# A change to a kernel

A Trainium2 kernel in raw Bass for eight cores. Each change is traced through the code before it is run; then its result is given, and at the end why.

## The inputs

From the reference program:

~~~python
D_MODEL = 1024
BATCH = 8
SEQ = 2048
DEPTH = 2
DEC_BATCH = 128
DEC_SEQ = 4
PAST_LEN = 16384
D_PLE = 256
EPS = 1e-6
A_GROUPS = 4
D_A = D_MODEL // 2
A_CH = D_A // A_GROUPS
CHUNK = 128
D_B = D_MODEL // 2
CONV_W = 3
C_GROUPS = 4
D_C = D_MODEL // 2
C_CH = D_C // C_GROUPS
POOL_WINDOWS = (2, 4, 8, 16)
MAX_WIN = 16
N_BRANCH = 3
SPLITS = (D_A, 2 * D_A, 2 * D_A + D_B, 2 * D_A + 2 * D_B, 2 * D_A + 3 * D_B, 2 * D_A + 3 * D_B + D_C)
D_IN_TOTAL = 2 * D_A + 3 * D_B + D_C + N_BRANCH * D_MODEL
D_FF = 2816
def setup_inputs(seed: int = 0) -> dict:
    key = jax.random.key(seed)
    ks = iter(jax.random.split(key, 48))
    def nrm(shape, scale):
        return jax.random.normal(next(ks), shape, jnp.float32) * scale
    def gain(shape):
        return 1.0 + nrm(shape, 0.05)
    L = DEPTH
    return {
        'x_prompt': nrm((BATCH, SEQ, D_MODEL), 1.0),
        'x_sample': nrm((DEC_BATCH, DEC_SEQ, D_MODEL), 1.0),
        'state_conv': nrm((L, DEC_BATCH, CONV_W - 1, D_B), 1.0),
        'state_pool': nrm((L, DEC_BATCH, MAX_WIN - 1, D_C), 1.0),
        'p_prompt': nrm((L, BATCH, SEQ, D_PLE), 1.0),
        'p_sample': nrm((L, DEC_BATCH, DEC_SEQ, D_PLE), 1.0),
        'g_ffn1': gain((L, D_MODEL)),
        'w_ffn1_up': nrm((L, D_MODEL, 2 * D_FF), D_MODEL ** -0.5),
        'w_ffn1_down': nrm((L, D_FF, D_MODEL), D_FF ** -0.5),
        'g_mix': gain((L, D_MODEL)),
        'w_in': nrm((L, D_MODEL, D_IN_TOTAL), D_MODEL ** -0.5),
        'a_ln_g': gain((L, D_A)),
        'a_ln_b': nrm((L, D_A), 0.02),
        'a_ws': nrm((L, A_GROUPS, CHUNK, CHUNK), 0.5 * CHUNK ** -0.5),
        'a_bs': 1.0 + nrm((L, A_GROUPS, CHUNK), 0.1),
        'a_out': nrm((L, D_A, D_MODEL), D_A ** -0.5),
        'b_conv': nrm((L, CONV_W, D_B), CONV_W ** -0.5),
        'b_out': nrm((L, D_B, D_MODEL), D_B ** -0.5),
        'c_w': nrm((L, C_GROUPS, C_CH, C_CH), C_CH ** -0.5),
        'c_scale': 1.0 + nrm((L, D_C), 0.1),
        'c_out': nrm((L, D_C, D_MODEL), D_C ** -0.5),
        'w_o': nrm((L, D_MODEL, D_MODEL), D_MODEL ** -0.5),
        'g_ffn2': gain((L, D_MODEL)),
        'w_ffn2_up': nrm((L, D_MODEL, 2 * D_FF), D_MODEL ** -0.5),
        'w_ffn2_down': nrm((L, D_FF, D_MODEL), D_FF ** -0.5),
        'g_ple': gain((L, D_MODEL)),
        'w_ple_gate': nrm((L, D_MODEL, D_MODEL), D_MODEL ** -0.5),
        'w_ple_proj': nrm((L, D_PLE, D_MODEL), D_PLE ** -0.5),
        'g_final': gain((D_MODEL,)),
    }
~~~

## The kernel

This version passes the check below. Parts that the changes do not touch are left out, as marked.

~~~python
import numpy as np
from contextlib import ExitStack
import concourse.bass as bass
import concourse.mybir as mybir
from concourse.bass_utils import run_bass_kernel_spmd
F32 = mybir.dt.float32
BF16 = mybir.dt.bfloat16
AF = mybir.ActivationFunctionType
ALU = mybir.AluOpType
L = 2
D = 1024
DFF = 2816
NF = DFF // 128
DIN = 6144
EPS = 1e-6
NUNIT = 20
UNIT = 1024
NTA = 3
NV = 56
TT = 1088
HEAD = 4
TAIL = 3
LAGS = {"down": (0, 1), "wo": (0, 2), "ple": (1, 3)}
APPLIES = {"down": 8, "wo": 2, "ple": 2, "up": 4, "u": 8, "xc": 8}
G_FFN1, G_MIX, G_FFN2, G_PLE, C_SCALE, B_CONV, LN_G, LN_B = 0, 8, 16, 24, 32, 36, 48, 52
MERGED = [4, 5, 6, 7, 16, 17, 18, 19]
BRANCHES = (1, 2, 0)
BRANCH_ROW = (0, 8, 12)
RSTDX_ENDS = [(4, 8), (8, 9)]
GROUPS = [[(0, 512), (512, 512)], [(0, 384), (384, 384), (768, 320)]]
PARTS = [[[("p", 0, 512)]] * 2, [[("p", 0, 384)]] * 2 + [[("p", 0, 256), ("s", 256, 64)]]]
BLOCKS = [[[0, 1, 2, 3], [4, 5, 6, 7]], [[0, 1, 2], [3, 4, 5], [6, 7, 8]]]
NBLK = [8, 9]
def group_of(t, i):
    return next(g for g, b in enumerate(BLOCKS[t]) if i in b)
def block(i):
    return i * 128, (64 if i == 8 else 128)
class Tally:
    def __init__(self):
        self.sems, self.value, self.after, self.make = {}, {}, {}, None
    def restart(self):
        self.value = {}
    def sem(self, name):
        if name not in self.sems:
            self.sems[name] = self.make(name)
        return self.sems[name]
    def tick(self, name, *key, by=1):
        self.value[name] = self.value.get(name, 0) + by
        self.after[name, key] = self.value[name]
        return self.sem(name), by
    def land(self, name, *key):
        return self.tick(name, *key, by=16)
    def done(self, name, *key):
        return self.sem(name), self.after.get((name, key), 1)
class Ring:
    def __init__(self):
        self.turn, self.held, self.at = 0, {}, {}
    def take(self, among, key, freed_by):
        i = among[self.turn % len(among)]
        self.turn += 1
        self.at[key] = (i, self.held.get(i))
        self.held[i] = freed_by
class CountingWalk:
    def matmul(self, *a, **k):
        return self
# ... lines 66 to 68 left out
    def __init__(self, e):
        self.e, self.seen = e, {}
    def wait_ge(self, sem, n):
        if self.seen.get(sem.num, 0) < n:
            self.seen[sem.num] = n
            self.e.wait_ge(sem, n)
def build_nc():
    nc = bass.Bass("TRN2", target_bir_lowering=False)
    def din(name, shape):
        return nc.dram_tensor(name, list(shape), F32, kind="ExternalInput").ap()
    def dout(name, shape):
        return nc.dram_tensor(name, list(shape), F32, kind="ExternalOutput").ap()
    x_d = din("xT", [8, 128, 2112])
# ... lines 82 to 97 left out
    T = Tally()
    tick, land, done = T.tick, T.land, T.done
    banks_ring, ringA, ringB, ringX, ringR, ringS, ringQ = (Ring() for _ in range(7))
    bank_at, tmpA_at, tmpB_at, xcb_at, rstd_at, stat_at, sq0_at = (r.at for r in (banks_ring, ringA, ringB, ringX, ringR, ringS, ringQ))
    ringX.held[0] = ("bd_cast",)
    slabs, unit_of, sent = {}, {}, []
    def plan_slabs(t, l):
        def ffn(w):
            for f in range(NF):
                slabs["up", t, l, w, f] = [(w_up[w][l, o, f], 8, 128) for o in range(2)]
            for d in range(8):
                slabs["down", t, l, w, d] = [(w_dn[w][l, d, :, a * 128:b * 128], b - a, 128) for a, b in ((0, 8), (8, 16), (16, NF))]
# ... lines 110 to 137 left out
    def send():
        while len(sent) < len(parts):
            n = len(sent)
            if n >= NUNIT and parts[n - NUNIT][0] not in last_use:
                return
            sent.append(parts[n])
            steps.append(("load", parts[n], last_use[parts[n - NUNIT][0]] if n >= NUNIT else None))
    def free_slab(key, event):
        last_use[key] = event
        send()
    def schedule():
        squares, sums, applies, late, jobs = [], [], [], [], []
        age = [0]
        def add(*step):
            steps.append(step)
        def item(*step):
            steps.append(step)
            age[0] += 1
            while squares and squares[0][0] <= age[0]:
                add("sq", *squares.pop(0)[1])
            while sums and sums[0][0] <= age[0]:
                stat()
            rate = APPLIES.get(step[0], 0)
            if step[0] == "ple" and applies and step[1] == 1 and applies[0][1] % 2:
                rate = 1
            if step[0] == "up" and not applies:
                for _ in range(min(len(late), 2)):
                    apply(late)
                    if not late:
                        for c in range(8):
# ... lines 168 to 171 left out
                for job in jobs.pop(0):
                    run_job(*job)
        def stat():
            t, n, d, g = sums.pop(0)[1]
            while any(entry[1] == (t, n, d, g) for entry in squares):
                add("sq", *squares.pop(0)[1])
            if (t, n, g) not in stat_at:
                ringS.take((6,) if (t, n) == (0, 8) else (6, 7), (t, n, g), ("ln", t, n, g))
            add("stat", t, n, d, g)
            if d == 7:
                scale(t, n, g)
        def scale(t, n, g):
            ringR.take((4 + g,) if (t, n) == (0, 8) else range(4), (t, n, g), ("apply", t, n, g, 7))
            add("rstd", t, n, g)
            for c in range(8):
                (late if (t, n) == (0, 8) else applies).append((t, n, g, c))
        def apply(queue):
            t, n, g, c = queue.pop(0)
            add("apply", t, n, g, c)
            if n == 8 and c % 2:
                add("yout", t, g, c // 2)
        def need(t, n, g):
            while any(entry[1][:2] == (t, n) and entry[1][3] == g for entry in sums):
                stat()
            while (t, n, g, 7) in applies:
                apply(applies)
            assert (t, n, g) in rstd_at
        def after_x(kind, t, n, d, g):
            sq_lag, sum_lag = LAGS[kind]
            if kind == "down" and g == len(GROUPS[t]) - 1:
                sum_lag = 2
            sums.append((age[0] + sum_lag, (t, n, d, g)))
            if n % 2 and d == 0:
                if g < 2:
                    ringB.take([g], ("sumsq", t, n, g), ("sqadd", t, n, 7, g))
                else:
                    ringX.take([0], ("sumsq", t, n, g), ("sqadd", t, n, 7, g))
            elif n % 2:
                ringA.take(range(NTA), ("sqf", t, n, d, g), ("sqadd", t, n, d, g))
            if sq_lag:
                squares.append((age[0] + sq_lag, (t, n, d, g)))
            else:
                add("sq", t, n, d, g)
        def bank(key, freed_by):
            banks_ring.take(free_banks, key, freed_by)
        def run_job(what, *k):
            if what == "sq0":
                ringQ.take(range(4), k, ("stat0",) + k)
                if k[2] == 0:
                    ringS.take((7,) if k[0] else (6, 7), (k[0], 0, k[1]), ("ln", k[0], 0, k[1]))
                add("sq0", *k)
            elif what == "rstd0":
                scale(k[0], 0, k[1])
            elif what == "biases":
                bank(("wsum", 0), ("biasmat", 0))
                bank(("wsum", 1), ("biasmat", 1))
                bank(("bdsum",), ("biassmat",))
                add("biases")
            else:
                add(what, *k)
        def first_norm(what, t, g, *chunks):
            return [(what, t, g, c) for c in chunks]
        add("setup")
        for q in range(4):
            add("xload", 0, q)
        add("vecs")
# ... lines 238 to 253 left out
        for t in range(2):
            G = GROUPS[t]
            ng = len(G)
            grp = range(ng)
            def ffn(l, w, t=t, ng=ng, grp=grp):
                n = 4 * l + 2 * w
                def up(f, g):
                    k = (t, l, w, f, g)
                    bank(("up_g",) + k, ("silu",) + k)
                    bank(("up_u",) + k, ("act",) + k)
                    ringA.take(range(NTA), ("silu",) + k, ("act",) + k)
                    need(t, n, g)
                    item("up", *k)
# ... lines 267 to 274 left out
                        add("state_in", l)
                    for g in grp:
                        up(f, g)
                    free_slab(("up", t, l, w, f), ("up_u", t, l, w, f, ng - 1))
                if w == 0:
                    add("pload", t, l)
                def down(d, g):
                    k = (t, l, w, d, g)
                    bank(("down",) + k, ("res",) + k)
                    item("down", *k)
                    after_x("down", t, n + 1, d, g)
                for d in range(8 - TAIL):
                    for g in grp:
# ... lines 288 to 296 left out
                def pc():
                    k = pcs_due.pop(0)
                    bank(("pc",) + k, ("pcs",) + k)
                    add("pc", *k)
# ... lines 301 to 326 left out
                def sgate():
                    k = sg_due.pop(0)
                    bank(("sg",) + k, ("sgb",) + k)
                    ringB.take(range(2), ("sgb",) + k, ("sgmul",) + k)
                    add("sgate", *k)
# ... lines 332 to 379 left out
                        after_x("wo", t, 4 * l + 2, d, g)
                        if g == ng - 1:
                            free_slab(("wo", t, l, d), ("wo", t, l, d, g))
            def ple(l, t=t, ng=ng, grp=grp):
                for g in grp:
                    need(t, 4 * l + 3, g)
                    for d in range(8):
                        k = (t, l, d, g)
                        bank(("pg",) + k, ("psig",) + k)
                        bank(("pp",) + k, ("pmul",) + k)
                        ringA.take(range(NTA), ("psig",) + k, ("pmul",) + k)
                        ringB.take(range(2), ("pmul",) + k, ("padd",) + k)
                        item("ple", *k)
                        after_x("ple", t, 4 * l + 4, d, g)
                        if g == ng - 1:
                            free_slab(("pg", t, l, d), ("pg",) + k)
                            if d % 4 == 3:
                                free_slab(("pp", t, l, d // 4), ("pp",) + k)
            for l in range(L):
                ffn(l, 0)
                mixer(l)
                ffn(l, 1)
                if l == L - 1:
                    assert not jobs
                    if t == 0:
                        for c in range(8):
                            add("xstage", c)
                        jobs += [[], [], first_norm("sq0", 1, 0, 0)]
                        jobs += [first_norm("stat0", 1, 0, c - 1) + first_norm("sq0", 1, 0, c) for c in range(1, 8)]
                        jobs += [first_norm("stat0", 1, 0, 7) + [("rstd0", 1, 0)]]
                        for g in (1, 2):
                            jobs += [first_norm("sq0", 1, g, 0, 1)]
                            jobs += [first_norm("stat0", 1, g, c - 2, c - 1) + first_norm("sq0", 1, g, c, c + 1) for c in (2, 4, 6)]
                            jobs += [first_norm("stat0", 1, g, 6, 7) + [("rstd0", 1, g)]]
                ple(l)
        while sums:
            stat()
        while applies:
            apply(applies)
    schedule()
    assert len(sent) == len(parts)
    with ExitStack() as es:
        def sb(name, shape, dt=F32):
            return es.enter_context(nc.sbuf_tensor("sb_" + name, list(shape), dt))
        xT = sb("xT", [128, 8, TT])
        hT = sb("hT", [128, 8, TT], BF16)
        R = sb("R", [128, 22, TT], BF16)
# ... lines 427 to 430 left out
        rstd = [sb(f"rstd{i}", [128, 512]) for i in range(6)]
        cinp = sb("cinp", [128, 2 + 1024])
        cins = sb("cins", [128, 4, 96])
        xcb = [sb(f"xcb{i}", [128, 15 + 512]) for i in range(3)]
        xcs = sb("xcs", [128, 4, 304])
# ... lines 436 to 440 left out
        ones_bf = sb("ones_bf", [128, 128], BF16)
# ... lines 442 to 450 left out
        banks = [es.enter_context(nc.psum_tensor(f"bank{i}", [128, 512], F32)) for i in range(8)]
        T.make = lambda name: es.enter_context(nc.semaphore("s_" + name))
# ... lines 453 to 457 left out
        def slab_views(key):
            return [units[unit_of[key, q]][:, 0:kc * c].rearrange("p (k c) -> p k c", c=c) for q, (_, kc, c) in enumerate(slabs[key])]
        def part_in(key, q):
            return done(f"unit{unit_of[key, q]}", key, q)
        def v_block(i):
            return R[:64, 20, 0:512] if i == 8 else v_rows[:, i * 512:(i + 1) * 512]
        def vcol(l, off, c):
            o = l * NV + off + c
            return vec_sb[:, o:o + 1]
        def gain_col(n, c):
            if n == 8:
                return vec_sb[:, L * NV + c:L * NV + c + 1]
            return vcol(n // 4, (G_FFN1, G_MIX, G_FFN2, G_PLE)[n % 4], c)
        def cols(t, g):
            c0, n = GROUPS[t][g]
            return c0, n, slice(c0, c0 + n)
        def stat_bank(t, nn, g):
            return banks[stat_at[t, nn, g][0]]
        def x_rows(c):
            return R[:, 4 + 2 * c:6 + 2 * c, :].rearrange("p a t -> p (a t)").bitcast(F32)
        def x_of(t, nn, c, cs):
            return x_rows(c)[:, cs] if (t, nn) == (1, 0) else xT[:, c, cs]
        def sq0_rows(key, n):
            o = sq0_at[key][0] * 512
            return R[:, 20:22, :].rearrange("p a t -> p (a t)")[:, o:o + n]
        def square(t, g, d):
            c0, n = GROUPS[t][g]
            if t:
                return R[:, d, c0:c0 + n]
            if g == 0:
                return R[:, d // 2, (d % 2) * 512:(d % 2) * 512 + 512]
            rows = (cinp[:, :] if d < 4 else xcs[:, :, :].rearrange("p a t -> p (a t)")).bitcast(BF16)
            return rows[:, (d % 4) * 512:(d % 4) * 512 + 512]
        def sum_rows(t, nn, g):
            if g < 2:
                i, freed = tmpB_at["sumsq", t, nn, g]
                return tmpB[i], freed
            i, freed = xcb_at["sumsq", t, nn, g]
            return xcb[i], freed
        def sqf_rows(*key):
            i, freed = tmpA_at[("sqf",) + key]
            return tmpA[i], freed
        def conv_runs(t, l, j, g):
            c0 = GROUPS[t][g][0]
            return [(cinp, 2 + c0 + o, 1, o, m) if what == "p" else (cins[:, j, :], 32, 16, o, m) for what, o, m in PARTS[t][g]]
        def tensor_program(e):
            w = Waits(e)
            def take(*key):
                b, freed = bank_at[key]
                if freed:
                    w.wait_ge(*done(*freed))
                return banks[b]
            def chain(out, pairs, each=None):
                last = None
                for i, (lt, rh) in enumerate(pairs):
                    if each:
                        w.wait_ge(*done(*each(i)))
                    last = e.matmul(out, lt, rh, start=(i == 0), stop=(i == len(pairs) - 1))
                return last
            def weights(*key):
                for q in range(len(slabs[key])):
                    w.wait_ge(*part_in(key, q))
                return slab_views(key)
            def take_stat(t, nn, g):
                freed = stat_at[t, nn, g][1]
                if freed:
                    w.wait_ge(*done(*freed))
                return stat_bank(t, nn, g)
            def from_h(t, nn, g, b, wt, cs, m):
                pairs = [(wt[:, kk, 0:m], hT[:, kk, cs]) for kk in range(8)]
                return chain(b, pairs, lambda kk: ("apply", t, nn, g, kk))
            for st in steps:
                kind, k = st[0], st[1:]
                if kind == "stat0":
                    t, g, c = k
                    n = cols(t, g)[1]
                    w.wait_ge(*done("consts"))
                    w.wait_ge(*done("sq0", *k))
                    e.matmul(take_stat(t, 0, g)[:, :n], ones_bf[:], sq0_rows(k, n), start=(c == 0), stop=(c == 7)).then_inc(*tick("stat0", *k))
                elif kind == "biases":
                    w.wait_ge(*done("bd_cast"))
                    for l in range(L):
                        b = take("wsum", l)
                        e.matmul(b[:, :], ones_bf[:], wsT_b[:, 4 * l:4 * l + 4, :], start=True, stop=True).then_inc(*tick("wsum", l))
                    b = take("bdsum")
                    e.matmul(b[:, :], ones_bf[0:64, :], bd_b[:, :, :], start=True, stop=True).then_inc(*tick("bdsum"))
                elif kind == "stat":
                    t, nn, d, g = k
                    c0, n, cs = cols(t, g)
                    if nn % 2:
                        if d == 7:
                            w.wait_ge(*done("sqadd", t, nn, d, g))
                            e.matmul(take_stat(t, nn, g)[:, :n], ones_bf[:], hT[:, 7, cs], start=True, stop=True).then_inc(*tick("stat", t, nn, g))
                        continue
                    w.wait_ge(*done("sq", t, nn, d, g))
                    src = square(t, g, d) if nn == 8 else (R if nn % 4 == 0 else hT)[:, d, cs]
                    last = e.matmul(take_stat(t, nn, g)[:, :n], ones_bf[:], src, start=(d == 0), stop=(d == 7))
                    if d == 7:
                        last.then_inc(*tick("stat", t, nn, g))
                elif kind == "up":
                    t, l, wh, f, g = k
# ... lines 559 to 563 left out
                    b = take("up_u", *k)
                    from_h(t, nn, g, b[:, :n], wu, cs, 128).then_inc(*tick("up_u", *k))
                elif kind == "down":
                    t, l, wh, d, g = k
# ... lines 568 to 578 left out
                elif kind == "v":
# ... lines 580 to 582 left out
                    b = take("v", *k)
                    chain(b[:m, :], [(hT[:, kk, t0:t0 + m], wv[kk // 2][:, kk % 2, :]) for kk in range(8)]).then_inc(*tick("v", *k))
                elif kind == "conv":
                    t, l, j, g = k
                    c0, n, cs = cols(t, g)
                    for wt, what in zip(weights("conv", t, l, j), ("cg", "xb", "bg")):
                        b = take(what, *k)
                        from_h(t, 4 * l + 1, g, b[:, :n], wt, cs, 128).then_inc(*tick(what, *k))
                elif kind == "pc":
                    t, l, j, g = k
# ... lines 593 to 595 left out
                    b = take("pc", *k)
                    e.matmul(b[:, :n], cw_b[:, l, j, :], R[:, 16 + j, cs], start=True, stop=True).then_inc(*tick("pc", *k))
                elif kind == "sgate":
                    t, l, j, g = k
# ... lines 600 to 639 left out
        def scalar_program(e):
            w = Waits(e)
            def tmpA_for(*key):
                i, freed = tmpA_at[key]
                if freed:
                    w.wait_ge(*done(*freed))
                return tmpA[i]
            def bank_of(*key):
                w.wait_ge(*done(*key))
                return banks[bank_at[key][0]]
            for st in steps:
                kind, k = st[0], st[1:]
                if kind == "sq0":
                    t, g, c = k
                    c0, n, cs = cols(t, g)
                    freed = sq0_at[k][1]
                    if freed:
                        w.wait_ge(*done(*freed))
                    w.wait_ge(*(done("xst%d" % c, c) if t else done("xin%d%d" % (g, c // 2), g, c // 2)))
                    e.activation(out=sq0_rows(k, n), in_=x_of(t, 0, c, cs), func=AF.Square).then_inc(*tick("sq0", *k))
                elif kind == "sq":
                    t, nn, d, g = k
                    c0, n, cs = cols(t, g)
                    if nn % 2:
                        w.wait_ge(*done("res", t, nn // 4, (nn % 4) // 2, d, g))
                    elif nn % 4:
# ... lines 666 to 675 left out
                    else:
                        dst = (R if nn % 4 == 0 else hT)[:, d, cs]
                    e.activation(out=dst, in_=xT[:, d, cs], func=AF.Square).then_inc(*tick("sq", *k))
                elif kind == "rstd":
                    t, nn, g = k
                    c0, n, cs = cols(t, g)
                    i, freed = rstd_at[k]
                    w.wait_ge(*done("consts"))
                    e.activation(out=scr[:, 0:1], in_=epsb[:, 0:1], func=AF.Ln)
                    if freed:
                        w.wait_ge(*done(*freed))
                    w.wait_ge(*(done("stat", t, nn, g) if nn else done("stat0", t, g, 7)))
                    e.activation(out=rstd[i][:, :n], in_=stat_bank(t, nn, g)[:, :n], func=AF.Ln, bias=epsb[:, 0:1], scale=1.0).then_inc(*tick("ln", *k))
                    w.wait_ge(*done("ln", *k))
                    e.activation(out=rstd[i][:, :n], in_=rstd[i][:, :n], func=AF.Exp, scale=-0.5).then_inc(*tick("rstd", *k))
                elif kind == "up":
                    n = cols(k[0], k[4])[1]
                    src = bank_of("up_g", *k)
                    e.activation(out=tmpA_for("silu", *k)[:, :n], in_=src[:, :n], func=AF.Silu).then_inc(*tick("silu", *k))
                elif kind == "u":
                    t, l, j, g = k
                    c0, n, cs = cols(t, g)
                    src = bank_of("u", *k)
                    e.activation(out=R[:, j, cs], in_=src[:, :n], func=AF.Gelu_apprx_tanh).then_inc(*tick("ugelu", *k))
                elif kind == "v":
                    t, l, i = k
# ... lines 702 to 704 left out
                    if i == 8 and l:
                        w.wait_ge(*done("va_out", l - 1))
                    e.activation(out=dst, in_=src[:m, :], func=AF.Gelu_apprx_tanh, accum_out=vstat[:m, i, 0:1]).then_inc(*tick("vgelu", *k))
                    w.wait_ge(*done("vgelu", *k))
                    e.activation(out=tmpA_for("vsq", *k)[:m, :], in_=dst, func=AF.Square, accum_out=vstat[:m, i, 1:2]).then_inc(*tick("vsq", *k))
                elif kind == "vstats":
                    w.wait_ge(*done("vvar", *k))
                    e.activation(out=vstat[:, :, 7], in_=vstat[:, :, 4], func=AF.Ln).then_inc(*tick("vln", *k))
                    w.wait_ge(*done("vln", *k))
                    e.activation(out=vstat[:, :, 5], in_=vstat[:, :, 7], func=AF.Exp, scale=-0.5).then_inc(*tick("vexp", *k))
                elif kind == "vn":
                    t, l, i = k
                    _, m = block(i)
                    w.wait_ge(*done("vnmr", t, l))
                    src = vg_s[:, :] if i == 8 else v_block(i)
                    e.activation(out=v_block(i), in_=src, func=AF.Identity, scale=vstat[:m, i, 5:6], bias=vstat[:m, i, 6:7]).then_inc(*tick("vn", *k))
                    if i == 8:
                        w.wait_ge(*done("vn", *k))
                        e.activation(out=vg_s[:, :], in_=vg_s[:, :], func=AF.Identity, scale=vstat[:m, i, 5:6], bias=vstat[:m, i, 6:7]).then_inc(*tick("vhat", l))
                elif kind == "conv":
                    n = cols(k[0], k[3])[1]
                    src = bank_of("cg", *k)
                    e.activation(out=tmpA_for("ccopy", *k)[:, :n], in_=src[:, :n], func=AF.Copy).then_inc(*tick("ccopy", *k))
                elif kind == "taps":
                    t, l, j, g = k
# ... lines 730 to 749 left out
                elif kind == "pc":
# ... lines 751 to 753 left out
                    w.wait_ge(*done("vec"))
                    e.activation(out=R[:, 12 + j, cs], in_=src[:, :n], func=AF.Copy, scale=vcol(l, C_SCALE, j)).then_inc(*tick("pcs", *k))
                elif kind == "merge":
                    n = cols(k[0], k[3])[1]
                    src = bank_of("gate", *k)
                    e.activation(out=tmpA_for("gsig", *k)[:, :n], in_=src[:, :n], func=AF.Sigmoid).then_inc(*tick("gsig", *k))
                elif kind == "ple":
                    n = cols(k[0], k[3])[1]
                    src = bank_of("pg", *k)
                    e.activation(out=tmpA_for("psig", *k)[:, :n], in_=src[:, :n], func=AF.Sigmoid).then_inc(*tick("psig", *k))
        def vector_program(e):
            w = Waits(e)
            taps_before = pool_before = None
            def tmpB_for(*key):
                i, freed = tmpB_at[key]
                if freed:
                    w.wait_ge(*done(*freed))
                return tmpB[i]
            def bank_of(*key):
                w.wait_ge(*done(*key))
                return banks[bank_at[key][0]]
            for st in steps:
# ... lines 776 to 804 left out
                            last = e.scalar_tensor_tensor(out=biass[:, l, js], in0=b[:, bs], scalar=lnb_k[:, l, j:j + 1], in1=biass[:, l, js],
                                                          op0=ALU.mult, op1=ALU.add)
                    last.then_inc(*tick("biassmat"))
                elif kind == "apply":
                    t, nn, g, c = k
                    c0, n, cs = cols(t, g)
                    r = rstd[rstd_at[t, nn, g][0]]
                    w.wait_ge(*done("vec"))
                    w.wait_ge(*done("rstd", t, nn, g))
                    if (t, nn) == (1, 0):
                        w.wait_ge(*done("pg", 0, L - 1, 7, 0 if c0 + n <= 512 else 1))
                    dst = xT if nn == 8 else hT
                    e.scalar_tensor_tensor(out=dst[:, c, cs], in0=x_of(t, nn, c, cs), scalar=gain_col(nn, c), in1=r[:, :n],
                                           op0=ALU.mult, op1=ALU.mult).then_inc(*tick("apply", *k))
                elif kind == "up":
                    t, l, wh, f, g = k
                    c0, n, cs = cols(t, g)
                    w.wait_ge(*done("silu", *k))
                    if l == 0 and wh == 0:
                        if f >= 20:
                            w.wait_ge(*done("stat0", t, len(GROUPS[t]) - 1, 7))
                        elif t == 1 and f >= 4:
                            w.wait_ge(*done("apply", 1, 0, 2, (f - 4) // 2))
                        elif t == 1:
                            w.wait_ge(*done("stat", 0, 8, 0))
                    b = bank_of("up_u", *k)
                    e.tensor_tensor(out=R[:, f, cs], in0=tmpA[tmpA_at[("silu",) + k][0]][:, :n], in1=b[:, :n], op=ALU.mult).then_inc(*tick("act", *k))
# ... lines 832 to 843 left out
                    w.wait_ge(*done("sq", *k))
                    if d:
                        if d > 1:
                            w.wait_ge(*done("sqadd", t, nn, d - 1, g))
                        e.tensor_tensor(out=hT[:, 7, cs] if d == 7 else total, in0=total, in1=sqf_rows(*k)[0][:, :n],
                                        op=ALU.add).then_inc(*tick("sqadd", *k))
                elif kind == "vstats":
                    t, l = k
                    w.wait_ge(*done("consts"))
                    w.wait_ge(*done("vsq", t, l, NBLK[t] - 1))
                    e.tensor_scalar(out=vstat[:, :, 2], in0=vstat[:, :, 0], scalar1=1.0 / 512.0, scalar2=None, op0=ALU.mult).then_inc(*tick("vmean", *k))
                    e.tensor_tensor(out=vstat[:, :, 3], in0=vstat[:, :, 0], in1=vstat[:, :, 0], op=ALU.mult).then_inc(*tick("vsum2", *k))
                    w.wait_ge(*done("vsum2", *k))
# ... lines 857 to 862 left out
                elif kind == "convh":
# ... lines 864 to 868 left out
                    w.wait_ge(*done("ws_cast"))
                    e.tensor_copy(out=cinp[:, 0:2], in_=hist_c[:, l, j, :]).then_inc(*tick("convh", *k))
                elif kind == "conv":
                    t, l, j, g = k
# ... lines 873 to 902 left out
                elif kind == "convs":
                    t, l, j = k
                    w.wait_ge(*done("cin", t, l, j, len(GROUPS[t]) - 1))
                    w.wait_ge(*done("convh", t, l, j))
                    e.tensor_copy(out=hist_c[:, l, j, :], in_=cinp[:, 1024:1026]).then_inc(*tick("convs", *k))
                elif kind == "xc":
                    t, l, j, g = k
# ... lines 910 to 916 left out
                    if g or t:
                        pt, pg = (t, g - 1) if g else (t - 1, len(GROUPS[t - 1]) - 1)
                        w.wait_ge(*done("xcs", pt, l, j, pg))
                    e.tensor_copy(out=buf[:, 0:15], in_=hist_p[:, l, j, :]).then_inc(*tick("xch", *k))
                    w.wait_ge(*done("xccopy", *k))
                    w.wait_ge(*done("xch", *k))
                    for what, po, m in PARTS[t][g]:
# ... lines 924 to 932 left out
                        for q in range(1, j + 2):
                            kk, lo = (2 ** (q - 1)) * sh, (2 ** q - 1) * sh
                            dst = lev[(q - 1) % 2][:, 0:tot]
                            if q > 1:
                                w.wait_ge(*done("lev", k, what, q - 1))
                            e.tensor_tensor(out=dst[:, lo:tot], in0=cur[:, lo:tot], in1=cur[:, lo - kk:tot - kk], op=ALU.add).then_inc(*tick("lev", k, what, q))
                            cur = dst
                        w.wait_ge(*done("lev", k, what, j + 1))
                        out = R[:, 16 + j, c0 + po:c0 + po + m]
                        if t == 0 and g == 0:
# ... lines 943 to 952 left out
                    e.tensor_copy(out=hist_p[:, l, j, :], in_=buf[:, m:m + 15]).then_inc(*tick("xcs", *k))
# ... lines 954 to 973 left out
                elif kind == "merge":
# ... lines 975 to 982 left out
                    else:
# ... lines 984 to 987 left out
                        dst = acc[:, :n] if br == BRANCHES[1] else R[:, MERGED[d], cs]
                        e.tensor_tensor(out=dst, in0=acc[:, :n], in1=ta[:, :n], op=ALU.add).then_inc(*tick("mg", *k))
                elif kind == "wo":
                    t, l, d, g = k
                    c0, n, cs = cols(t, g)
                    b = bank_of("wo", *k)
                    e.tensor_tensor(out=xT[:, d, cs], in0=xT[:, d, cs], in1=b[:, :n], op=ALU.add).then_inc(*tick("wores", *k))
                elif kind == "ple":
                    t, l, d, g = k
# ... lines 997 to 1001 left out
                    w.wait_ge(*done("pmul", *k))
                    e.tensor_tensor(out=xT[:, d, cs], in0=xT[:, d, cs], in1=tb[:, :n], op=ALU.add).then_inc(*tick("padd", *k))
        def gpsimd_program(e):
            w = Waits(e)
            for st in steps:
# ... lines 1007 to 1022 left out
                elif kind == "setup_loads":
                    e.dma_start(out=cw_b[:], in_=c_w.rearrange("l g c d -> c l g d")).then_inc(*land("cw"))
                elif kind == "load":
                    (key, q), event = k
# ... lines 1027 to 1031 left out
                    u = unit_of[key, q]
                    e.dma_start(out=units[u][:, 0:kc * c], in_=src).then_inc(*land(f"unit{u}", key, q))
                elif kind == "pload":
                    t, l = k
                    c0, c1 = (1024, 2112) if t else (0, 1024)
                    if t or l:
                        pt, pl = (t, 0) if l else (t - 1, 1)
                        w.wait_ge(*done("pp", pt, pl, 7, len(GROUPS[pt]) - 1))
                    e.dma_start(out=pT[:, :, 0:c1 - c0], in_=p_d[l, :, :, c0:c1].rearrange("k p t -> p k t")).then_inc(*land("pin", t, l))
                elif kind == "vn" and k[2] == 8:
                    l = k[1]
# ... lines 1043 to 1047 left out
        def sync_program(e):
            w = Waits(e)
            for st in steps:
                kind, k = st[0], st[1:]
                if kind == "vecs":
                    e.dma_start(out=vec_sb[:], in_=vecs).then_inc(*land("vec"))
                elif kind == "xload":
                    g, q = k
                    c0, n, cs = cols(0, g)
                    if g:
                        for part in range(2):
                            w.wait_ge(*part_in(("up", 0, 0, 0, 0), part))
                    e.dma_start(out=xT[:, 2 * q:2 * q + 2, cs], in_=x_d[2 * q:2 * q + 2, :, cs].rearrange("c p t -> p c t")).then_inc(*land("xin%d%d" % (g, q), g, q))
                elif kind == "xstage":
                    c = k[0]
                    w.wait_ge(*done("down", 0, L - 1, 1, 7, 1))
                    e.dma_start(out=x_rows(c), in_=x_d[c, :, 1024:2112]).then_inc(*land("xst%d" % c, c))
                elif kind == "xback":
                    c = k[0]
                    w.wait_ge(*done("yout%d" % (c // 2), 0, 1, c // 2))
                    e.dma_start(out=xT[:, c, :], in_=x_d[c, :, 1024:2112]).then_inc(*land("xre%d" % c, c))
                elif kind == "yout":
                    t, g, q = k
                    c0, n, cs = cols(t, g)
                    w.wait_ge(*done("apply", t, 8, g, 2 * q + 1))
                    o = t * 1024 + c0
                    e.dma_start(out=y_d[2 * q:2 * q + 2, :, o:o + n].rearrange("c p t -> p c t"), in_=xT[:, 2 * q:2 * q + 2, cs]).then_inc(*land("yout%d" % q, t, g, q))
                elif kind == "setup_loads":
                    w.wait_ge(*done("up_u", 0, 0, 0, HEAD - 1, 0))
                    e.dma_start(out=wsT_f, in_=wsT_d.rearrange("l g s t -> s (l g) t")).then_inc(*land("wsin"))
                    e.dma_start(out=bd_f, in_=bd_d.rearrange("l g s t -> s (l g) t")).then_inc(*land("bdin"))
                    for l in range(L):
                        e.dma_start(out=bias4[:, l, :], in_=bias4_d[l].partition_broadcast(128)).then_inc(*land("biasin"))
                        e.dma_start(out=biass[:, l, :], in_=biass_d[l].partition_broadcast(128)).then_inc(*land("biasin"))
                elif kind == "state_in":
                    l = k[0]
                    if l:
                        w.wait_ge(*done("conv_out", l - 1))
                        w.wait_ge(*done("pool_out", l - 1))
                        w.wait_ge(*done("va", l - 1))
                    else:
                        w.wait_ge(*done("stat", 0, 8, 1))
                    e.dma_start(out=cins[:, :, 0:32], in_=sconv[l]).then_inc(*land("stc", l))
                    e.dma_start(out=xcs[:, :, 0:240], in_=spool[l]).then_inc(*land("stp", l))
                    e.dma_start(out=lng[:, :], in_=lng_d[l].partition_broadcast(64)).then_inc(*land("lnin", l, 0))
                    e.dma_start(out=lnb[:, :], in_=lnb_d[l].partition_broadcast(64)).then_inc(*land("lnin", l))
                elif kind == "vn" and k[2] == 8:
                    l = k[1]
                    w.wait_ge(*done("va", l))
                    e.dma_start(out=va_s[l], in_=vg_s[:, :]).then_inc(*land("va_out", l))
                elif kind == "conv_out":
                    l = k[0]
                    w.wait_ge(*done("convs", 1, l, 3))
                    e.dma_start(out=conv_p[l], in_=hist_c[:, l, :, :]).then_inc(*land("conv_out", l, 0))
                    e.dma_start(out=conv_s[l], in_=cins[:, :, 64:96]).then_inc(*land("conv_out", l))
                elif kind == "pool_out":
                    l = k[0]
                    w.wait_ge(*done("xcs", 1, l, 3, 2))
                    w.wait_ge(*done("xccopy", 1, l, 3, 2))
                    e.dma_start(out=pool_p[l], in_=hist_p[:, l, :, :]).then_inc(*land("pool_out", l, 0))
                    e.dma_start(out=pool_s[l], in_=xcs[:, :, 64:304]).then_inc(*land("pool_out", l))
            for name in ("va_out", "conv_out", "pool_out") + tuple("yout%d" % q for q in range(4)):
                w.wait_ge(T.sem(name), T.value[name])
# ... lines 1111 to 1128 left out
    def tiled(w, c):
        w = f(w)
        k = w.shape[1] // 128
        return f(w.reshape(L, k, 128, w.shape[2] // c, c).transpose(0, 3, 2, 1, 4).reshape(L, w.shape[2] // c, 128, k * c))
# ... lines 1133 to 1171 left out
        rows = np.concatenate([xpr[c], xsa[sl].transpose(1, 0, 2).reshape(64, D)])
# ... lines 1173 to 1176 left out
        rows = np.concatenate([ppr[:, c], psa[:, sl].transpose(0, 2, 1, 3).reshape(L, 64, 256)], axis=1)
# ... lines 1178 to 1180 left out
_NC_CACHE = {}
# ... lines 1182 to 1188 left out
    rows = [np.asarray(r[c]["yT"]).reshape(D, 2112).T for c in range(8)]
# ... lines 1190 to 1201 left out
~~~

## The check

Each version is built for the chip and then run in the instruction-level simulator with its race detector on. The run must end, and the outputs must be finite and agree with the reference within bounds. A version can fail by a data race, a semaphore race, a deadlock, NaN or inf, wrong values, a read of memory that it has not written, or a refusal by the build. The simulator fills memory that was never written with NaN and refuses most reads of bytes that still belong to an earlier tile. The race detector takes semaphore waits and drains, with what follows from them, as order. Queue order serves between TensorE's matmuls and transposes, except in the row-tile case below; on another engine it does not order a compute instruction's write after an earlier compute instruction's read, whatever the distance. It also counts as data races, when nothing orders them, two engines on one PSUM bank and 32-partition quadrant, reads included; two matmuls from different row tiles of one tiling mode into one bank and quadrant; and two Pool instructions in which different Q7 cores both read or both write the same 16 partitions, the cores being counted from each operand's start partition. A wait on an engine's compute instruction covers its earlier compute instructions. Most reads of SBUF or PSUM bytes last written under another tensor's name are refused, padding included.

## Change 1, to the kernel above

~~~diff
--- before.py
+++ after.py
@@ -26,7 +26,6 @@
 MERGED = [4, 5, 6, 7, 16, 17, 18, 19]
 BRANCHES = (1, 2, 0)
 BRANCH_ROW = (0, 8, 12)
-RSTDX_ENDS = [(4, 8), (8, 9)]
 GROUPS = [[(0, 512), (512, 512)], [(0, 384), (384, 384), (768, 320)]]
 PARTS = [[[("p", 0, 512)]] * 2, [[("p", 0, 384)]] * 2 + [[("p", 0, 256), ("s", 256, 64)]]]
 BLOCKS = [[[0, 1, 2, 3], [4, 5, 6, 7]], [[0, 1, 2], [3, 4, 5], [6, 7, 8]]]
@@ -158,7 +157,7 @@
             while sums and sums[0][0] <= age[0]:
                 stat()
             rate = APPLIES.get(step[0], 0)
-            if step[0] == "ple" and applies and step[1] == 1 and applies[0][1] % 2:
+            if step[0] == "ple" and applies and (step[1] == 1 and applies[0][1] % 2 or applies[0][:2] == (1, 0)):
                 rate = 1
             if step[0] == "up" and not applies:
                 for _ in range(min(len(late), 2)):
@@ -176,7 +175,7 @@
             while any(entry[1] == (t, n, d, g) for entry in squares):
                 add("sq", *squares.pop(0)[1])
             if (t, n, g) not in stat_at:
-                ringS.take((6,) if (t, n) == (0, 8) else (6, 7), (t, n, g), ("ln", t, n, g))
+                ringS.take((6, 7), (t, n, g), ("ln", t, n, g))
             add("stat", t, n, d, g)
             if d == 7:
                 scale(t, n, g)
@@ -195,7 +194,7 @@
                 stat()
             while (t, n, g, 7) in applies:
                 apply(applies)
-            assert (t, n, g) in rstd_at
+            assert (t, n, g) in rstd_at or (t, n) == (1, 0)
         def after_x(kind, t, n, d, g):
             sq_lag, sum_lag = LAGS[kind]
             if kind == "down" and g == len(GROUPS[t]) - 1:
@@ -218,16 +217,23 @@
             if what == "sq0":
                 ringQ.take(range(4), k, ("stat0",) + k)
                 if k[2] == 0:
-                    ringS.take((7,) if k[0] else (6, 7), (k[0], 0, k[1]), ("ln", k[0], 0, k[1]))
+                    ringS.take((6, 7), (0, 0, k[1]), ("ln", 0, 0, k[1]))
                 add("sq0", *k)
             elif what == "rstd0":
                 scale(k[0], 0, k[1])
+            elif what == "statx":
+                ringS.take((6, 7), (1, 0) + k, ("ln", 1, 0) + k)
+                add("statx", *k)
+                add("rstd", 1, 0, *k)
             elif what == "biases":
                 bank(("wsum", 0), ("biasmat", 0))
                 bank(("wsum", 1), ("biasmat", 1))
                 bank(("bdsum",), ("biassmat",))
                 add("biases")
             else:
+                if what == "sqx" and k[0]:
+                    for g in range(3):
+                        ringX.take(range(3), ("sqx", k[0], g), ("sqxadd", k[0], g))
                 add(what, *k)
         def first_norm(what, t, g, *chunks):
             return [(what, t, g, c) for c in chunks]
@@ -278,6 +284,10 @@
                     free_slab(("up", t, l, w, f), ("up_u", t, l, w, f, ng - 1))
                 if w == 0:
                     add("pload", t, l)
+                if (t, l, w) == (0, L - 1, 1):
+                    for c in range(8):
+                        add("xpre", c)
+                    jobs.extend([[], []] + [[("sqx", c)] for c in range(8)] + [[("statx", 0), ("statx", 1)], [("statx", 2)]])
                 def down(d, g):
                     k = (t, l, w, d, g)
                     bank(("down",) + k, ("res",) + k)
@@ -383,6 +393,8 @@
             def ple(l, t=t, ng=ng, grp=grp):
                 for g in grp:
                     need(t, 4 * l + 3, g)
+                    if (t, l, g) == (0, L - 1, 1):
+                        applies.extend((1, 0, gg, c) for gg in range(3) for c in range(8))
                     for d in range(8):
                         k = (t, l, d, g)
                         bank(("pg",) + k, ("psig",) + k)
@@ -404,13 +416,6 @@
                     if t == 0:
                         for c in range(8):
                             add("xstage", c)
-                        jobs += [[], [], first_norm("sq0", 1, 0, 0)]
-                        jobs += [first_norm("stat0", 1, 0, c - 1) + first_norm("sq0", 1, 0, c) for c in range(1, 8)]
-                        jobs += [first_norm("stat0", 1, 0, 7) + [("rstd0", 1, 0)]]
-                        for g in (1, 2):
-                            jobs += [first_norm("sq0", 1, g, 0, 1)]
-                            jobs += [first_norm("stat0", 1, g, c - 2, c - 1) + first_norm("sq0", 1, g, c, c + 1) for c in (2, 4, 6)]
-                            jobs += [first_norm("stat0", 1, g, 6, 7) + [("rstd0", 1, g)]]
                 ple(l)
         while sums:
             stat()
@@ -475,6 +480,14 @@
             return banks[stat_at[t, nn, g][0]]
         def x_rows(c):
             return R[:, 4 + 2 * c:6 + 2 * c, :].rearrange("p a t -> p (a t)").bitcast(F32)
+        def x_pre(c):
+            o = c % 3 * 2
+            return hT[:, o:o + 2, :].rearrange("p a t -> p (a t)").bitcast(F32)
+        def rstd_rows(t, nn, g):
+            c0, n, cs = cols(t, g)
+            if (t, nn) == (1, 0):
+                return xcs[:, :, :].rearrange("p a t -> p (a t)")[:, cs]
+            return rstd[rstd_at[t, nn, g][0]][:, :n]
         def x_of(t, nn, c, cs):
             return x_rows(c)[:, cs] if (t, nn) == (1, 0) else xT[:, c, cs]
         def sq0_rows(key, n):
@@ -486,7 +499,7 @@
                 return R[:, d, c0:c0 + n]
             if g == 0:
                 return R[:, d // 2, (d % 2) * 512:(d % 2) * 512 + 512]
-            rows = (cinp[:, :] if d < 4 else xcs[:, :, :].rearrange("p a t -> p (a t)")).bitcast(BF16)
+            rows = cinp[:, :].bitcast(BF16) if d < 4 else R[:, 20:22, :].rearrange("p a t -> p (a t)")
             return rows[:, (d % 4) * 512:(d % 4) * 512 + 512]
         def sum_rows(t, nn, g):
             if g < 2:
@@ -534,6 +547,11 @@
                     w.wait_ge(*done("consts"))
                     w.wait_ge(*done("sq0", *k))
                     e.matmul(take_stat(t, 0, g)[:, :n], ones_bf[:], sq0_rows(k, n), start=(c == 0), stop=(c == 7)).then_inc(*tick("stat0", *k))
+                elif kind == "statx":
+                    g = k[0]
+                    c0, n, cs = cols(1, g)
+                    w.wait_ge(*done("sqxadd", 7, g))
+                    e.matmul(take_stat(1, 0, g)[:, :n], ones_bf[:], hT[:, 6, cs], start=True, stop=True).then_inc(*tick("statx", g))
                 elif kind == "biases":
                     w.wait_ge(*done("bd_cast"))
                     for l in range(L):
@@ -655,8 +673,22 @@
                     freed = sq0_at[k][1]
                     if freed:
                         w.wait_ge(*done(*freed))
-                    w.wait_ge(*(done("xst%d" % c, c) if t else done("xin%d%d" % (g, c // 2), g, c // 2)))
-                    e.activation(out=sq0_rows(k, n), in_=x_of(t, 0, c, cs), func=AF.Square).then_inc(*tick("sq0", *k))
+                    w.wait_ge(*done("xin%d%d" % (g, c // 2), g, c // 2))
+                    e.activation(out=sq0_rows(k, n), in_=xT[:, c, cs], func=AF.Square).then_inc(*tick("sq0", *k))
+                elif kind == "sqx":
+                    c = k[0]
+                    w.wait_ge(*done("xpre%d" % (c % 3), c))
+                    for g in range(3):
+                        n, cs = cols(1, g)[1:]
+                        if c:
+                            i, freed = xcb_at["sqx", c, g]
+                            if freed:
+                                w.wait_ge(*done(*freed))
+                            dst = xcb[i][:, :n]
+                        else:
+                            w.wait_ge(*done("xcs", 0, L - 1, 3, 1))
+                            dst = rstd_rows(1, 0, g)
+                        e.activation(out=dst, in_=x_pre(c)[:, cs], func=AF.Square).then_inc(*tick("sqx", c, g))
                 elif kind == "sq":
                     t, nn, d, g = k
                     c0, n, cs = cols(t, g)
@@ -679,15 +711,16 @@
                 elif kind == "rstd":
                     t, nn, g = k
                     c0, n, cs = cols(t, g)
-                    i, freed = rstd_at[k]
+                    freed = rstd_at[k][1] if k in rstd_at else None
+                    row = rstd_rows(*k)
                     w.wait_ge(*done("consts"))
                     e.activation(out=scr[:, 0:1], in_=epsb[:, 0:1], func=AF.Ln)
                     if freed:
                         w.wait_ge(*done(*freed))
-                    w.wait_ge(*(done("stat", t, nn, g) if nn else done("stat0", t, g, 7)))
-                    e.activation(out=rstd[i][:, :n], in_=stat_bank(t, nn, g)[:, :n], func=AF.Ln, bias=epsb[:, 0:1], scale=1.0).then_inc(*tick("ln", *k))
+                    w.wait_ge(*(done("stat", t, nn, g) if nn else done("statx", g) if t else done("stat0", t, g, 7)))
+                    e.activation(out=row, in_=stat_bank(t, nn, g)[:, :n], func=AF.Ln, bias=epsb[:, 0:1], scale=1.0).then_inc(*tick("ln", *k))
                     w.wait_ge(*done("ln", *k))
-                    e.activation(out=rstd[i][:, :n], in_=rstd[i][:, :n], func=AF.Exp, scale=-0.5).then_inc(*tick("rstd", *k))
+                    e.activation(out=row, in_=row, func=AF.Exp, scale=-0.5).then_inc(*tick("rstd", *k))
                 elif kind == "up":
                     n = cols(k[0], k[4])[1]
                     src = bank_of("up_g", *k)
@@ -808,13 +841,16 @@
                 elif kind == "apply":
                     t, nn, g, c = k
                     c0, n, cs = cols(t, g)
-                    r = rstd[rstd_at[t, nn, g][0]]
                     w.wait_ge(*done("vec"))
                     w.wait_ge(*done("rstd", t, nn, g))
+                    if (t, nn) == (0, 7):
+                        w.wait_ge(*done("sqx", 7, 2))
+                        w.wait_ge(*done("statx", 2))
                     if (t, nn) == (1, 0):
+                        w.wait_ge(*done("xst%d" % c, c))
                         w.wait_ge(*done("pg", 0, L - 1, 7, 0 if c0 + n <= 512 else 1))
                     dst = xT if nn == 8 else hT
-                    e.scalar_tensor_tensor(out=dst[:, c, cs], in0=x_of(t, nn, c, cs), scalar=gain_col(nn, c), in1=r[:, :n],
+                    e.scalar_tensor_tensor(out=dst[:, c, cs], in0=x_of(t, nn, c, cs), scalar=gain_col(nn, c), in1=rstd_rows(t, nn, g),
                                            op0=ALU.mult, op1=ALU.mult).then_inc(*tick("apply", *k))
                 elif kind == "up":
                     t, l, wh, f, g = k
@@ -822,7 +858,7 @@
                     w.wait_ge(*done("silu", *k))
                     if l == 0 and wh == 0:
                         if f >= 20:
-                            w.wait_ge(*done("stat0", t, len(GROUPS[t]) - 1, 7))
+                            w.wait_ge(*(done("stat", 0, 8, 1) if t else done("stat0", 0, 1, 7)))
                         elif t == 1 and f >= 4:
                             w.wait_ge(*done("apply", 1, 0, 2, (f - 4) // 2))
                         elif t == 1:
@@ -847,6 +883,17 @@
                             w.wait_ge(*done("sqadd", t, nn, d - 1, g))
                         e.tensor_tensor(out=hT[:, 7, cs] if d == 7 else total, in0=total, in1=sqf_rows(*k)[0][:, :n],
                                         op=ALU.add).then_inc(*tick("sqadd", *k))
+                elif kind == "sqx":
+                    c = k[0]
+                    for g in range(3):
+                        n, cs = cols(1, g)[1:]
+                        summed = rstd_rows(1, 0, g)
+                        if c:
+                            w.wait_ge(*done("sqx", c, g))
+                            if c > 1:
+                                w.wait_ge(*done("sqxadd", c - 1, g))
+                            e.tensor_tensor(out=hT[:, 6, cs] if c == 7 else summed, in0=summed, in1=xcb[xcb_at["sqx", c, g][0]][:, :n],
+                                            op=ALU.add).then_inc(*tick("sqxadd", c, g))
                 elif kind == "vstats":
                     t, l = k
                     w.wait_ge(*done("consts"))
@@ -1058,6 +1105,12 @@
                         for part in range(2):
                             w.wait_ge(*part_in(("up", 0, 0, 0, 0), part))
                     e.dma_start(out=xT[:, 2 * q:2 * q + 2, cs], in_=x_d[2 * q:2 * q + 2, :, cs].rearrange("c p t -> p c t")).then_inc(*land("xin%d%d" % (g, q), g, q))
+                elif kind == "xpre":
+                    c = k[0]
+                    w.wait_ge(*done("up_u", 0, L - 1, 1, NF - 1, 1))
+                    if c > 2:
+                        w.wait_ge(*done("sqx", c - 3, 2))
+                    e.dma_start(out=x_pre(c), in_=x_d[c, :, 1024:2112]).then_inc(*land("xpre%d" % (c % 3), c))
                 elif kind == "xstage":
                     c = k[0]
                     w.wait_ge(*done("down", 0, L - 1, 1, 7, 1))
@@ -1087,6 +1140,7 @@
                         w.wait_ge(*done("va", l - 1))
                     else:
                         w.wait_ge(*done("stat", 0, 8, 1))
+                        w.wait_ge(*done("apply", 1, 0, 2, 7))
                     e.dma_start(out=cins[:, :, 0:32], in_=sconv[l]).then_inc(*land("stc", l))
                     e.dma_start(out=xcs[:, :, 0:240], in_=spool[l]).then_inc(*land("stp", l))
                     e.dma_start(out=lng[:, :], in_=lng_d[l].partition_broadcast(64)).then_inc(*land("lnin", l, 0))
~~~

### Trace

1. The diff, hunk by hunk.
 - `RSTDX_ENDS` is removed.
 - The `ple` rate also becomes 1 when `applies[0][:2] == (1, 0)`.
 - `stat()` takes banks `(6, 7)` for every norm. The `(6,)` choice for (0, 8) is gone.
 - The assert in `need` admits (1, 0).
 - `run_job`: `sq0` takes from (6, 7). `statx` takes a stat bank and adds steps `statx` and `rstd`. `sqx` takes `xcb` slots.
 - Before the last down of t=0: eight `xpre` loads and twelve job lists.
 - `ple(1)` of t=0, at g=1, queues 24 (1, 0) applies. The old jobs there are removed.
 - New views: `x_pre` (hT rows 0..5) and `rstd_rows` (xcs). The second half of `square` moves from xcs to R rows 20..21.
 - TensorE gains `statx`, ScalarE `sqx` and a changed `rstd`, VectorE `sqx` adds and new `apply` waits, sync `xpre` and one extra `state_in` wait.

2. Shapes. `x_pre(c)` is two hT rows of 1088 bf16, 4352 bytes, which equals 1088 fp32 and so columns 1024:2112 of x. `c % 3 * 2` gives rows 0-1, 2-3, 4-5. Row 6 takes the final sum and row 7 stays with the n=7 sum. xcs holds 4*304 = 1216 fp32, at least 1088. An xcb buffer holds 527 columns and the widest write is 384. The new operands are SBUF ones for ScalarE and VectorE, and the matmul output is fp32 in PSUM with at most 384 columns, inside one bank. These fit.

3. Does an `xpre` load overwrite hT while TensorE still reads it? It waits `done("up_u", 0, L - 1, 1, NF - 1, 1)`, the last up matmul of the last group. Matmuls complete in program order, as the Trainium skill's TensorE page states, so all earlier hT reads are covered. From c=3 the load also waits `sqx (c-3, 2)`, the last square that read the slot. Each slot has its own semaphore `xpre%d`, so two loads in flight never share one; c and c+3 are ordered by that wait. No hazard remains.

4. The `sqx` chain. For c=0, ScalarE writes xcs after `done("xcs", 0, L - 1, 3, 1)`. For c=1, VectorE waits `sqx (1, g)`, a later ScalarE increment that covers the c=0 square. Adds for c>1 wait on the previous add. At c=7 the output is `hT[:, 6, cs]`, which no `x_pre` slot contains. The xcb slot is reused on `sqxadd`, the event given to `ringX.take`. The chain is ordered.

5. When are the jobs issued? The tail of `item` is partly left out (lines 168 to 171), but the printed end is `for job in jobs.pop(0): run_job(*job)`, one list per pop. With one pop per item from the first down item, the lists fall as follows: items 1 and 2 are empty, items 3..10 run `sqx` 0..7, item 11 runs `statx` 0 and 1, item 12 runs `statx` 2. The down has 8*2 = 16 items, so `assert not jobs` holds.

6. Which stat banks are held at item 11? The down of (0, 1, 1) has n + 1 = 7, so each item calls `after_x("down", 0, 7, d, g)`. That appends to `sums` for every d. For d=0, g=0 the age is 1 with lag 1, so `stat()` runs at item 2. For d=0, g=1 the lag is 2, which makes it due at item 4. At that first call `(t, n, g) not in stat_at` is true, so `ringS.take((6, 7), (0, 7, g), ("ln", 0, 7, g))` runs. The reservation is made at d=0, though TensorE issues a matmul for odd nn only at `d == 7` and passes over the rest with `continue`. From item 4 the two banks are held by `("ln", 0, 7, 0)` and `("ln", 0, 7, 1)`.

7. What does `statx` 0 receive? `ringS.take((6, 7), (1, 0, 0), ("ln", 1, 0, 0))` is the third take after those began. Consecutive turns over two banks alternate, so it returns the bank of (0, 7, 0), with `freed = ("ln", 0, 7, 0)`. `statx` 1 gets the other bank with `("ln", 0, 7, 1)`. `statx` 2 gets the first bank again, freed by `("ln", 1, 0, 0)`.

8. Could `ln (0, 7, 0)` come before `statx` 0? The five d of the head part use items 1..10. d=7 of group 0 cannot be issued before the loop `for d in range(8 - TAIL)` ends at item 10. The tail order is partly left out, but three tail d remain for each group. With group 0 first, d=7 is item 13 and its stat is due at item 14. Under any order that keeps d ascending, d=5 and d=6 come first, so d=7 of a group is at item 13 at the earliest. `statx` 0, at item 11, therefore precedes `stat (0, 7, 7, 0)` in `steps`.

9. The waits on the engines.
 - TensorE at `statx` 0 waits `sqxadd (7, 0)`, which closes, then `take_stat(1, 0, 0)` runs `w.wait_ge(*done("ln", 0, 7, 0))`.
 - `ln (0, 7, 0)` is incremented by ScalarE in `rstd (0, 7, 0)`, after `done("stat", 0, 7, 0)`.
 - `stat (0, 7, 0)` is incremented by the TensorE matmul at d=7, which lies behind `statx` 0 in TensorE's stream.
 - ScalarE also has `rstd (1, 0, 0)` first, waiting `done("statx", 0)`. If `ln` stands at N, (1, 0, 0..2) tick it to N+1..N+3 and (0, 7, 0) to N+4, so TensorE waits for N+4 while ScalarE cannot produce N+1.
 TensorE and ScalarE thus wait on each other.

10. Could the wait be dropped? `Waits.seen` drops one only if a value at least as high was already awaited. N+4 is the value of a later increment, and earlier TensorE waits on `ln` are for earlier norms. `Tally.done` looks up the value recorded for that key; a fallback of 1 would need the key to be missing, but `rstd (0, 7, 0)` does tick it. A different pop rate does not help much: `assert not jobs` follows the down, and `apply (0, 7)` itself waits `statx 2`. If the jobs came after the group 0 stat, `statx` 1 would still wait for `ln (0, 7, 1)`, the stat of the last group, due after item 16.

11. The remaining places. The (1, 0) applies wait `xst%d`, and `rstd_rows` in xcs is protected from `state_in` by the wait on `apply (1, 0, 2, 7)`. The new `square` rows R 20..21 replace xcs; `act` at f >= 20 in t=1 waits `stat (0, 8, 1)`, whose matmuls are the readers. Nothing there acts before item 11 of the down.

12. Weighing. The copied x, the squares and the sums run cleanly up to `statx` 0. The bank reservation made at d=0 for n=7 then puts the release of the bank behind the instruction that wants it. The cycle holds on every schedule the printed lines allow, and no race precedes it. The forecast is a hang with TensorE stopped at `take_stat(1, 0, 0)`.

Verdict before the run: it deadlocks (chance of passing: 5 in 100).

### Result

The version deadlocked.

~~~text
DeadlockException: Deadlock detected!
simulate(): machine quiescent with 5 timeline(s) still parked — deadlock:
  Core 0: PE waits for ACT, ACT waits for PE.
  Core 0: PE is stuck at I-8102 (EventSemaphore, just before kernel.py:554): s_ln (Sem136) is 14 and must be >= 18. ACT I-22369 (Activation, kernel.py:721) would add 1, but comes 1 instruction after I-22368, where ACT is stuck; 30 more instructions would add to it.
  Core 0: ACT is stuck at I-22368 (EventSemaphore, just before kernel.py:721): s_statx (Sem172) is 0 and must be >= 1. PE I-8103 (Matmult, kernel.py:554) would add 1, but comes 1 instruction after I-8102, where PE is stuck; 2 more instructions would add to it.
  Core 0: PL is stuck at I-31256 (EventSemaphore, just before kernel.py:1080): s_down (Sem133) is 59 and must be >= 62. PE I-8132 (Matmult, kernel.py:528) would add 1, but comes 30 instructions after I-8102, where PE is stuck; 100 more instructions would add to it.
  Core 0: DVE is stuck at I-27067 (EventSemaphore, just before kernel.py:884): s_sq (Sem164) is 106 and must be >= 107. ACT I-22379 (Activation, kernel.py:710) would add 1, but comes 11 instructions after I-22368, where ACT is stuck; 213 more instructions would add to it.
  Core 0: SP is stuck at I-31919 (EventSemaphore, just before kernel.py:1117): s_down (Sem133) is 59 and must be >= 64. PE I-8132 (Matmult, kernel.py:528) would add 1, but comes 30 instructions after I-8102, where PE is stuck; 100 more instructions would add to it.
~~~

## Trying a fix

Steps 6, 7 and 9 found it: PE at line 554 needs `s_ln` 18, has 14; ACT at line 721 needs `s_statx` 1. The take for (0, 7, g) at d=0 is premature: odd norms touch the bank only at d=7, so the repair defers it.

~~~diff
--- before.py
+++ after.py
@@ -175,5 +175,5 @@
             while any(entry[1] == (t, n, d, g) for entry in squares):
                 add("sq", *squares.pop(0)[1])
-            if (t, n, g) not in stat_at:
+            if (t, n, g) not in stat_at and (n % 2 == 0 or d == 7):
                 ringS.take((6, 7), (t, n, g), ("ln", t, n, g))
             add("stat", t, n, d, g)
~~~

The three `statx` takes now precede those of (0, 7, 0) and (0, 7, 1). Each `ln` event that `take_stat` awaits then belongs to an earlier step, so the cycle is gone. Odd norms read `stat_at` only for d=7 and in `rstd`, so no lookup is missing. The risk is a race that the hang hid, in the reuse of `xcs`, `hT` or R rows 20 and 21 across left-out lines; the printed waits appear to cover those. Chance of passing: 86 in 100.

The patched version passed the check.

The run confirms that the deadlock is gone and that no race or wrong value lay behind it on the copied rows; the patched version was not run on a chip. The patch cures the fault and keeps every part of the change. Norm 7 now waits at d=7 for `ln` (1, 0, 1) and (1, 0, 2), the order that sharing two banks requires. No other printed reservation needs mending.

## Why change 1 failed

The rule is in `Ring.take` and `take_stat`: a bank's new holder waits for the previous holder's event, so that event must not depend on work that lies behind the wait in its engine's stream. Here `ln` (0, 7, 0) depends on the d=7 matmul, which lies behind `statx` 0 in TensorE's stream.

In the passing kernel the early reservation also stood, but its jobs were queued after the down, just before `ple(l)`, and took their bank in `ple`, past the norm 7 sums. A chip would hang too: each of two engines is stopped at a semaphore wait, and the increment that it needs lies behind the other's wait.

The trace in hindsight. The forecast was right, and steps 6 to 9 decided it. The passing run of the patched version, which moves only the reservation of odd norms, bears them out.

Step 5 assumed one pop per item because lines of `item` are left out; s_down at 59 settles it, since the three earlier downs of t=0 give 48 and 59 - 48 = 11. Step 8 relied on a tail order partly left out, but its bound of item 13 holds for any order with d ascending. Step 12's "no race precedes it" fits the first run, which reported only the deadlock, and the patched version passed with the race detector on.

To carry over. When a new user is added to a rotating bank ring, check whether any present holder reserves its turn earlier than its first real access, and whether that holder's release depends on work that lies behind the new user in an engine's stream.
